# Selected down-projection weight units of the small experts multiplied straight from the loaded fp32 data, with split counters and slot rotation renumbered

A Trainium2 kernel in raw Bass, reviewed for correctness before it was run.

## The reference

~~~python
import jax, jax.numpy as jnp
from jax import lax
import numpy as np
D_MODEL = 1024
BATCH = 1
SEQ = 256
DEPTH = 2
CHUNK = 64
Q_BLOCK = 128
MLA_HEADS = 8
MLA_Q_LORA = 384
MLA_KV_LORA = 256
MLA_NOPE_DIM = 64
MLA_ROPE_DIM = 32
MLA_V_DIM = 64
ROPE_THETA = 10000.0
SWA_Q_HEADS = 8
SWA_KV_HEADS = 2
SWA_HEAD_DIM = 64
SWA_WINDOW = 128
SWA_WINDOW_CHUNKS = SWA_WINDOW // CHUNK
DENSE_FF = 2816
N_EXPERTS = 8
TOP_K = 2
EXPERT_FF = 3584
N_DENSE = (DEPTH + 1) // 2
N_MOE = DEPTH // 2
N_BRANCHES = 2
RMS_EPS = 1e-6
NEG_INF = -1e30
IN_SIZES = (
    MLA_Q_LORA,
    MLA_KV_LORA,
    MLA_ROPE_DIM,
    SWA_Q_HEADS * SWA_HEAD_DIM,
    SWA_KV_HEADS * SWA_HEAD_DIM,
    SWA_KV_HEADS * SWA_HEAD_DIM,
    N_BRANCHES * D_MODEL,
)
IN_COLS = sum(IN_SIZES)
IN_OFFSETS = [int(v) for v in np.cumsum(IN_SIZES)[:-1]]
kernel_name = "hybrid_mla_swa_sink_moe_streaming"
def rms_norm(x, g):
    xf = x.astype(jnp.float32)
    y = xf * lax.rsqrt(jnp.mean(xf * xf, axis=-1, keepdims=True) + RMS_EPS)
    return (y * g.astype(jnp.float32)).astype(x.dtype)
def rope_tables(seq_len):
    inv_freq = 1.0 / (ROPE_THETA ** (np.arange(0, MLA_ROPE_DIM, 2, dtype=np.float32) / MLA_ROPE_DIM))
    ang = np.arange(seq_len, dtype=np.float32)[:, None] * inv_freq[None, :]
    return jnp.asarray(np.cos(ang)), jnp.asarray(np.sin(ang))
def apply_rope(x, cos, sin):
    half = x.shape[-1] // 2
    x1, x2 = x[..., :half], x[..., half:]
    cos = cos.astype(x.dtype)
    sin = sin.astype(x.dtype)
    return jnp.concatenate([x1 * cos - x2 * sin, x1 * sin + x2 * cos], axis=-1)
def alibi_slopes(n_heads):
    return (2.0 ** (-8.0 * (np.arange(n_heads, dtype=np.float32) + 1.0) / n_heads)).astype(np.float32)
def mla_attention(q_lat, kv_lat, k_rope, g_qn, g_kvn, w_q_up, w_kv_up):
    B, S, _ = q_lat.shape
    cos, sin = rope_tables(S)
    q = (rms_norm(q_lat, g_qn) @ w_q_up).reshape(B, S, MLA_HEADS, MLA_NOPE_DIM + MLA_ROPE_DIM)
    q_nope = q[..., :MLA_NOPE_DIM]
    q_rope = apply_rope(q[..., MLA_NOPE_DIM:], cos[:, None, :], sin[:, None, :])
    kv = (rms_norm(kv_lat, g_kvn) @ w_kv_up).reshape(B, S, MLA_HEADS, MLA_NOPE_DIM + MLA_V_DIM)
    k_nope, v = kv[..., :MLA_NOPE_DIM], kv[..., MLA_NOPE_DIM:]
    k_rope = apply_rope(k_rope, cos, sin)
    scale = (MLA_NOPE_DIM + MLA_ROPE_DIM) ** -0.5
    outs = []
    for i in range(S // Q_BLOCK):
        qs, qe = i * Q_BLOCK, (i + 1) * Q_BLOCK
        s = (jnp.einsum('bqhd,bkhd->bhqk', q_nope[:, qs:qe], k_nope[:, :qe])
             + jnp.einsum('bqhr,bkr->bhqk', q_rope[:, qs:qe], k_rope[:, :qe]))
        s = s.astype(jnp.float32) * scale
        q_chunk = (qs + np.arange(Q_BLOCK)) // CHUNK
        k_chunk = np.arange(qe) // CHUNK
        mask = k_chunk[None, :] <= q_chunk[:, None]
        s = jnp.where(mask, s, NEG_INF)
        p = jax.nn.softmax(s, axis=-1).astype(v.dtype)
        outs.append(jnp.einsum('bhqk,bkhd->bqhd', p, v[:, :qe]))
    return jnp.concatenate(outs, axis=1).reshape(B, S, MLA_HEADS * MLA_V_DIM)
def shift_chunks(a, n):
    if n == 0:
        return a
    return jnp.concatenate([jnp.zeros_like(a[:, :n]), a[:, :-n]], axis=1)
def swa_attention(q, k, v, sinks):
    B, S, _ = q.shape
    NC = S // CHUNK
    W = SWA_WINDOW_CHUNKS
    G = SWA_Q_HEADS // SWA_KV_HEADS
    q = q.reshape(B, NC, CHUNK, SWA_KV_HEADS, G, SWA_HEAD_DIM)
    k = k.reshape(B, NC, CHUNK, SWA_KV_HEADS, SWA_HEAD_DIM)
    v = v.reshape(B, NC, CHUNK, SWA_KV_HEADS, SWA_HEAD_DIM)
    kb = jnp.concatenate([shift_chunks(k, W - 1 - w) for w in range(W)], axis=2)
    vb = jnp.concatenate([shift_chunks(v, W - 1 - w) for w in range(W)], axis=2)
    s = jnp.einsum('bcqkgd,bcjkd->bckgqj', q, kb).astype(jnp.float32) * (SWA_HEAD_DIM ** -0.5)
    qpos = np.arange(CHUNK)
    jpos = np.arange(W * CHUNK)
    dist = np.abs((W - 1) * CHUNK + qpos[:, None] - jpos[None, :]).astype(np.float32)
    slopes = alibi_slopes(SWA_Q_HEADS).reshape(SWA_KV_HEADS, G)
    s = s - slopes[:, :, None, None] * dist
    valid = (np.arange(NC)[:, None] - (W - 1) + jpos[None, :] // CHUNK) >= 0
    s = jnp.where(valid[None, :, None, None, None, :], s, NEG_INF)
    sink = sinks.astype(jnp.float32).reshape(SWA_KV_HEADS, G)[None, None, :, :, None, None]
    m = jnp.maximum(jnp.max(s, axis=-1, keepdims=True), sink)
    p = jnp.exp(s - m)
    p = (p / (jnp.sum(p, axis=-1, keepdims=True) + jnp.exp(sink - m))).astype(v.dtype)
    o = jnp.einsum('bckgqj,bcjkd->bcqkgd', p, vb)
    return o.reshape(B, S, SWA_Q_HEADS * SWA_HEAD_DIM)
def swiglu(h, w_gate, w_up, w_down):
    return (jax.nn.silu(h @ w_gate) * (h @ w_up)) @ w_down
def moe_swiglu(h, w_router, w_gate, w_up, w_down):
    logits = (h @ w_router).astype(jnp.float32)
    top_vals, top_idx = lax.top_k(logits, TOP_K)
    top_w = jax.nn.softmax(top_vals, axis=-1)
    combine = jnp.sum(jax.nn.one_hot(top_idx, N_EXPERTS, dtype=jnp.float32) * top_w[..., None], axis=-2)
    combine = combine.astype(h.dtype)
    y = jnp.zeros_like(h)
    for e in range(N_EXPERTS):
        y = y + combine[..., e:e + 1] * swiglu(h, w_gate[e], w_up[e], w_down[e])
    return y
def setup_inputs(seed: int = 0) -> dict:
    key = jax.random.key(seed)
    ks = jax.random.split(key, 32)
    f32 = jnp.float32
    def nrm(k, shape, fan_in):
        return jax.random.normal(k, shape, f32) * (fan_in ** -0.5)
    def gain(k, shape):
        return 1.0 + 0.1 * jax.random.normal(k, shape, f32)
    return {
        "x": jax.random.normal(ks[0], (BATCH, SEQ, D_MODEL), f32),
        "g_attn_norm": gain(ks[1], (DEPTH, D_MODEL)),
        "w_in": nrm(ks[2], (DEPTH, D_MODEL, IN_COLS), D_MODEL),
        "b_gate": 0.1 * jax.random.normal(ks[3], (DEPTH, N_BRANCHES * D_MODEL), f32),
        "g_q_norm": gain(ks[4], (DEPTH, MLA_Q_LORA)),
        "w_q_up": nrm(ks[5], (DEPTH, MLA_Q_LORA, MLA_HEADS * (MLA_NOPE_DIM + MLA_ROPE_DIM)), MLA_Q_LORA),
        "g_kv_norm": gain(ks[6], (DEPTH, MLA_KV_LORA)),
        "w_kv_up": nrm(ks[7], (DEPTH, MLA_KV_LORA, MLA_HEADS * (MLA_NOPE_DIM + MLA_V_DIM)), MLA_KV_LORA),
        "sinks": jax.random.normal(ks[8], (DEPTH, SWA_Q_HEADS), f32),
        "w_br_mla": nrm(ks[9], (DEPTH, MLA_HEADS * MLA_V_DIM, D_MODEL), MLA_HEADS * MLA_V_DIM),
        "w_br_swa": nrm(ks[10], (DEPTH, SWA_Q_HEADS * SWA_HEAD_DIM, D_MODEL), SWA_Q_HEADS * SWA_HEAD_DIM),
        "w_out": nrm(ks[11], (DEPTH, D_MODEL, D_MODEL), D_MODEL),
        "g_ffn_norm": gain(ks[12], (DEPTH, D_MODEL)),
        "dense_w_gate": nrm(ks[13], (N_DENSE, D_MODEL, DENSE_FF), D_MODEL),
        "dense_w_up": nrm(ks[14], (N_DENSE, D_MODEL, DENSE_FF), D_MODEL),
        "dense_w_down": nrm(ks[15], (N_DENSE, DENSE_FF, D_MODEL), DENSE_FF),
        "w_router": nrm(ks[16], (N_MOE, D_MODEL, N_EXPERTS), D_MODEL),
        "moe_w_gate": nrm(ks[17], (N_MOE, N_EXPERTS, D_MODEL, EXPERT_FF), D_MODEL),
        "moe_w_up": nrm(ks[18], (N_MOE, N_EXPERTS, D_MODEL, EXPERT_FF), D_MODEL),
        "moe_w_down": nrm(ks[19], (N_MOE, N_EXPERTS, EXPERT_FF, D_MODEL), EXPERT_FF),
        "g_final": gain(ks[20], (D_MODEL,)),
    }
def reference(x, g_attn_norm, w_in, b_gate, g_q_norm, w_q_up, g_kv_norm, w_kv_up, sinks,
              w_br_mla, w_br_swa, w_out, g_ffn_norm, dense_w_gate, dense_w_up, dense_w_down,
              w_router, moe_w_gate, moe_w_up, moe_w_down, g_final):
    for l in range(DEPTH):
        h = rms_norm(x, g_attn_norm[l])
        proj = h @ w_in[l]
        q_lat, kv_lat, k_rope, q_swa, k_swa, v_swa, gate_pre = jnp.split(proj, IN_OFFSETS, axis=-1)
        o_mla = mla_attention(q_lat, kv_lat, k_rope, g_q_norm[l], g_kv_norm[l], w_q_up[l], w_kv_up[l])
        o_swa = swa_attention(q_swa, k_swa, v_swa, sinks[l])
        gates = jax.nn.sigmoid((gate_pre + b_gate[l]).astype(jnp.float32)).astype(x.dtype)
        g_mla, g_swa = gates[..., :D_MODEL], gates[..., D_MODEL:]
        merged = g_mla * (o_mla @ w_br_mla[l]) + g_swa * (o_swa @ w_br_swa[l])
        x = x + merged @ w_out[l]
        h = rms_norm(x, g_ffn_norm[l])
        if l % 2 == 0:
            i = l // 2
            x = x + swiglu(h, dense_w_gate[i], dense_w_up[i], dense_w_down[i])
        else:
            i = l // 2
            x = x + moe_swiglu(h, w_router[i], moe_w_gate[i], moe_w_up[i], moe_w_down[i])
    return rms_norm(x, g_final)
_drawn_inputs = setup_inputs
def setup_inputs(seed=0):
    import zlib
    import numpy as np
    out = dict(_drawn_inputs(seed))
    spreads = {}
    factors = {'g_q_norm': 3.485, 'sinks': 2.873}
    for name, (base, spread) in spreads.items():
        noise = np.random.default_rng([zlib.crc32(name.encode()), seed]).standard_normal(out[name].shape)
        drawn = base * np.exp(spread * noise) if base else spread * noise
        out[name] = __import__('jax').numpy.asarray(drawn.astype(out[name].dtype))
    for name, factor in factors.items():
        out[name] = (out[name] * factor).astype(out[name].dtype)
    return out
~~~

## The kernel before

This version passed the check below.

Parts that the change does not touch are left out, as marked.

~~~python
from contextlib import ExitStack
import concourse.bass as bass
from concourse import mybir
F32 = mybir.dt.float32
F32R = mybir.dt.float32r
I32 = mybir.dt.int32
ALU = mybir.AluOpType
ACT = mybir.ActivationFunctionType
AX = mybir.AxisListType.X
P = 128
D = 1024
SEQ = 256
NB = SEQ // P
KD = D // P
DEPTH = 2
CHUNK = 64
HEADS = 8
NOPE, ROPE, VD = 64, 32, 64
QK = NOPE + ROPE
HALF = ROPE // 2
Q_LORA, KV_LORA = 384, 256
KQ, KKV = Q_LORA // P, KV_LORA // P
SW_KV, SW_D = 2, 64
FF = 2816
NE = 8
EFF = 3584
EPS = 1e-6
MLA_SCALE = float(QK) ** -0.5
SWA_SCALE = float(SW_D) ** -0.5
SLOPES = [2.0 ** (-8.0 * (h + 1.0) / HEADS) for h in range(HEADS)]
C_KV = Q_LORA
C_KR = C_KV + KV_LORA
C_QS = C_KR + ROPE
C_KS = C_QS + HEADS * SW_D
C_VS = C_KS + SW_KV * SW_D
C_GATE = C_VS + SW_KV * SW_D
PROJ = [(0, 512), (512, 512), (1024, C_GATE - 1024)]
UNIT = 2048
HALVED = 2
R = 6
S, SE = 3, 4
N = 512
def group_at(j):
    return 0 if j == 0 else 4 + 6 * (j - 1)
def down_at(j, groups):
    return 8 + 6 * j if j < groups - 1 else 4 + 6 * (groups - 1)
EG = EFF // N
EU = 6 * EG
DG = -(-FF // N)
assert EU % R == 0 and EU % S == 0
K_COS = 0
K_SIN = K_COS + NB * HALF
K_DIST = K_SIN + NB * HALF
K_IDENT = K_DIST + SEQ
K_BEFORE = K_IDENT + P
K_IOTA = K_BEFORE + P
K_LOWER = K_IOTA + SEQ
K_KEY = K_LOWER + NE * NE
K_SPARE = K_KEY + NE
K_FOLD = K_SPARE + 2 * NB
K_ALL = K_FOLD + P
SPARE = NE * P
SMALL = P // 2
SMALL_AT = (1, 3, 5)
G_LAYER = KD + KQ + KKV + KD
G_ATTN, G_Q, G_KV, G_FFN = 0, KD, KD + KQ, KD + KQ + KKV
FILLS = []
for kind in range(2):
    for b in range(NB):
        per = 4 // (b + 1)
        step = 1 + kind
        FILLS += [(kind, b, list(range(h + r, h + r + step * per, step)))
                  for h in range(0, HEADS, step * per) for r in range(step)]
NF = len(FILLS)
LAST = [max(f for f, x in enumerate(FILLS) if x[:2] == (kind, b)) for kind in range(2) for b in range(NB)]
MLA_FILLS = sum(x[0] == 0 for x in FILLS)
EXPS = [sum(len(x[2]) for x in FILLS[:f + 1]) for f in range(NF)]
AUG = QK + NB
QT_FILLS = 8
def trunk(nc, x, w_in, b_gate, w_q_up, w_kv_up, sinks, w_br_mla, w_br_swa, w_out, dense_w_gate, dense_w_up,
          dense_w_down, w_router, moe_w_gate, moe_w_up, moe_w_down, g_final, x_turned, gain_columns, consts,
          mask_rows, out, by_slot, rows_out):
    units = []
    at = {}
    def rows(w, k0, kt, c0, n):
        units.append((w[k0 * P:(k0 + kt) * P, c0:c0 + n].rearrange("(k p) n -> p k n", p=P), kt, n))
    for l in range(DEPTH):
        at[l, "in"] = len(units)
        for c0, n in PROJ:
            rows(w_in[l], 0, 4, c0, n)
            rows(w_in[l], 4, 4, c0, n)
        at[l, "gate0"] = len(units)
        rows(w_in[l], 0, 4, C_GATE, N)
        rows(w_in[l], 4, 4, C_GATE, N)
        at[l, "q"] = len(units)
        for i in range(2):
            rows(w_q_up[l], 0, KQ, i * 4 * QK, 4 * QK)
        at[l, "kv"] = len(units)
        rows(w_kv_up[l], 0, KKV, 0, D)
        at[l, "gate"] = len(units)
        for g in range(1, 4):
            rows(w_in[l], 0, 4, C_GATE + g * N, N)
            rows(w_in[l], 4, 4, C_GATE + g * N, N)
        at[l, "br"] = len(units)
        for w in (w_br_mla, w_br_swa):
            for n in range(2):
                rows(w[l], 0, 4, n * N, N)
        at[l, "out"] = len(units)
        for h in range(2):
            for n in range(2):
# ... lines 111 to 124 left out
    UM = len(units)
    assert UM == at[1, "ffn"]
    with ExitStack() as ctx:
# ... lines 128 to 137 left out
        def sem(name):
            return ctx.enter_context(nc.semaphore(name))
# ... lines 140 to 239 left out
        A = [ctx.enter_context(nc.psum_tensor(f"A{i}", [P, N], F32)) for i in range(4)]
        T = [ctx.enter_context(nc.psum_tensor(f"T{i}", [P, N], F32)) for i in range(2)]
        DN = [ctx.enter_context(nc.psum_tensor(f"DN{i}", [P, N], F32)) for i in range(2)]
        TB = T + DN
# ... lines 244 to 269 left out
        NORM_AT = {0: 1, 2: 2, 1: 3, 3: 4, 4: 6}
# ... lines 271 to 297 left out
        lmax_ready, lexp_done = sem("lmax_ready"), sem("lexp_done")
        routed, selected, comb_ready = sem("routed"), sem("selected"), sem("comb_ready")
        picked, gathered = sem("picked"), sem("gathered")
        he_hi, he_lo = sem("he_hi"), sem("he_lo")
        cw_T, cw_out = sem("cw_T"), sem("cw_out")
        zero_set, zero_landed = sem("zero_set"), sem("zero_landed")
        weighed, scattered, he_landed = sem("weighed"), sem("scattered"), sem("he_landed")
        rows_landed_out, weights_known, back_landed = sem("rows_out"), sem("weights_known"), sem("back_landed")
        pool_own = sem("pool_own")
        ordered = sem("ordered")
        gate_out, folded, low_out = sem("gate_out"), sem("folded"), sem("low_out")
        oe_full, oe_act, oe_dve = sem("oe_full"), sem("oe_act"), sem("oe_dve")
        last_full, last_added, last_squared = sem("last_full"), sem("last_added"), sem("last_squared")
        X_DENSE = 4 + 4 * DG
        X_AGAIN = 4 + 2 * NB
        def times(e, per):
            return 0 if e is None else e * per
        def spreads(n, e):
            return 1 if n == 0 else e + 2
        def spreads_here(n, e):
            return n > 0 or e == NE - 1
        SLOTS = [(UM + i) % S for i in range(S)] + [S]
        def in_main(u):
            return UM <= u < UM + NE * EU
        def split_slot(u, e=None):
            s = SLOTS[(u - UM + times(e, EU)) % SE] if in_main(u) else u % S
            return (whi[:, s, :], wlo[:, s, :]) if s < S else (whi_more[:], wlo_more[:])
        def split_hi(act, u, e=None):
            n = UNIT if u >= UM else units[u][1] * units[u][2]
            act.wait_ge(raw_landed[u % R], 16 * (u // R + 1) + times(e, 16 * EU // R))
            g = u - UM + times(e, EU) if in_main(u) else None
            if g is not None and g >= SE:
                act.wait_ge(unit_used, UM + g - SE + 1)
            elif g == S:
                act.wait_ge(unit_used, UM)
            elif u >= S:
                act.wait_ge(unit_used, u - S + 1 + times(e, EU))
            nc.scalar.activation(split_slot(u, e)[0][:, :n], raw[:, u % R, :n], ACT.Copy).then_inc(hi_done, 1)
        def split_lo(dve, u, e=None):
            n = UNIT if u >= UM else units[u][1] * units[u][2]
            dve.wait_ge(hi_done, u + 1 + times(e, EU))
            hi, lo = split_slot(u, e)
            nc.vector.tensor_tensor(lo[:, :n], raw[:, u % R, :n], hi[:, :n].bitcast(F32), ALU.subtract
                                    ).then_inc(lo_done, 1)
        class Lead:
            def __init__(self, eng, split, first, last, e=None):
                self.eng, self.split, self.next, self.last, self.e = eng, split, first, last, e
            def to(self, u):
                while self.next < min(u, self.last):
                    self.split(self.eng, self.next, self.e)
                    self.next += 1
        def split_tile(u, kk, n, c0=0, width=None, e=None):
            a = kk * n + c0
            b = a + (n if width is None else width)
            hi, lo = split_slot(u, e)
            return hi[:, a:b], lo[:, a:b]
        def product(o, hi, lo, wh, wl, start, stop):
            nc.tensor.matmul(o, hi, wh, start=start, stop=False)
            nc.tensor.matmul(o, hi, wl, start=False, stop=False)
            return nc.tensor.matmul(o, lo, wh, start=False, stop=stop)
        def stacked(o, hi_lo, wh, wl, start, stop):
            nc.tensor.matmul(o, hi_lo, wh, start=start, stop=False)
            return nc.tensor.matmul(o, hi_lo, wl, start=False, stop=stop)
        def vm(b, n):
            return pj[:, b, n * 4 * VD:(n + 1) * 4 * VD].rearrange("p (h d) -> p h d", h=4)
        def qk_target(i):
            if i < 4:
                return qT[0:QK, 2 * i:2 * i + 2, :].rearrange("p h t -> p (h t)"), QK, N, MLA_SCALE
            return kT[0:QK, 2 * i - 8:2 * i - 6, :].rearrange("p h t -> p (h t)"), QK, N, 1.0
        BR = [[A[:2], A[2:]], [DN, T]]
        MB = A[:2] + T
        KV = [A[:2], DN]
        QB = T + A[:2] + T + DN
        QT_ORDER = [0, 1, 4, 5, 2, 3, 6, 7]
        OUT = [DN, A[2:]]
        COUNTS = [A[2]] + DN
        def is_small(n, e):
            return n == 0 and e in SMALL_AT
        def folds(e, j):
            return EG * SMALL_AT.index(e) + j + 1
        def narrow(bank):
            return bank[:, :4 * SMALL].rearrange("p (k t) -> p k t", k=4)
        def turned_bank(j):
            return T[1] if j == EG else T[(j - 1) % 2]
        def turned(j, b):
            return T[b] if j < DG else A[2 + b]
        def down_order(j):
            if j < DG:
                return [(b, h, [DN, T][b][h]) for b in range(NB) for h in range(2)]
            return [(b, h, A[2 * b + h]) for h in range(2) for b in range(NB)]
        block = ctx.enter_context(nc.Block())
        @block.sync
        def _(sp):
            def load_half(u, src, n, half, landed):
                sp.dma_start(raw[:, u, half * 2 * n:(half + 1) * 2 * n].rearrange("p (k n) -> p k n", k=2),
                             src[:, 2 * half:2 * half + 2, :]).then_inc(landed, 16)
            def load_turned(i, k0, k1):
                c = slice(0 if k0 == 0 else KD + k0 * SEQ, KD + k1 * SEQ)
                sp.dma_start(xT[:, c], x_turned[:, c]).then_inc(turned_landed[i], 16)
            def load(u, dst_u, src, kt, n, e=None):
                if u >= R:
                    sp.wait_ge(lo_done, u - R + 1 + times(e, EU))
                sp.dma_start(raw[:, dst_u, :kt * n].rearrange("p (k n) -> p k n", k=kt), src
                             ).then_inc(raw_landed[dst_u], 16)
            for u, (src, kt, n) in enumerate(units):
                if u == 0:
                    load_turned(0, 0, 2)
                if u < HALVED:
                    load_half(u, src, n, 0, first_landed[u])
                    if u == 0:
                        load_turned(1, 2, 4)
                    load_half(u, src, n, 1, raw_landed[u])
                    if u == 0:
                        load_turned(2, 4, KD)
                else:
                    load(u, u % R, src, kt, n)
                if u == 2:
                    sp.dma_start(xs[:], x[0].rearrange("(b p) d -> p b d", p=P)).then_inc(x_landed, 16)
                if u == 4:
                    sp.dma_start(cst[:], consts).then_inc(const_landed, 16)
                if u == 10:
                    sp.wait_ge(zero_set, 1)
                    sp.dma_start(by_slot[0:SPARE, :].rearrange("(e p) d -> p e d", p=P),
                                 zero[:].unsqueeze(1).broadcast_to([P, NE, D])).then_inc(zero_landed, 16)
            def expert_loads(base, e, which):
                gate, up, dn = (w[bass.ds(which, 1)].rearrange("a u p k n -> p (a u) k n")
                                for w in (moe_w_gate, moe_w_up, moe_w_down))
                i = 0
                def take(src, kt, n):
                    nonlocal i
                    load(base + i, (base + i) % R, src, kt, n, e)
                    i += 1
                for j in range(EG + 1):
# ... lines 431 to 437 left out
            expert_loads(UM, 0, 0)
            sp.wait_ge(ordered, 1)
            for e in range(1, NE):
                expert_loads(UM, e, sp.value_load(expert_at[0:1, e:e + 1], min_val=0, max_val=NE - 1))
            sp.wait_ge(routed, 1)
            more = sp.value_load(flag[0:1, 0:1], min_val=0, max_val=1)
            with sp.If(more > 0):
                with sp.Fori(0, NE) as e:
                    expert_loads(UM + NE * EU, e, e)
            for b in range(NB):
                sp.wait_ge(rows_ready, NB + b + 1)
                sp.dma_start(out[0, b * P:(b + 1) * P, :], gout[:, b, :]).then_inc(out_landed, 16)
            sp.wait_ge(out_landed, 16 * NB)
        @block.scalar
        def _(act):
# ... lines 453 to 478 left out
            def first_high(u, half, landed, signal):
                act.wait_ge(landed, 16)
                c = slice(half * 2 * N, (half + 1) * 2 * N)
                nc.scalar.activation(whi[:, u, c], raw[:, u, c], ACT.Copy).then_inc(signal, 1)
            act.dma_start(gcol[:], gain_columns).then_inc(gain_landed, 16)
            def split_head(base, e):
                Lead(act, split_hi, base, base + S, e).to(base + S)
            act.wait_ge(ones_set, 2)
            nc.scalar.activation(st[:, 14:15], eps[:], ACT.Square)
            for l in range(DEPTH):
# ... lines 489 to 508 left out
                for g, (c0, n) in enumerate(PROJ):
                    u = at[l, "in"] + 2 * g + 1
                    lead.to(u + 3)
                    act.wait_ge(unit_used, u + 1)
                    act.wait_ge(norm_inv, NORM_AT[l])
                    nc.scalar.activation(pj[:, 0, c0:c0 + n], A[2 * (g % 2)][:, :n], ACT.Copy,
# ... lines 515 to 546 left out
                for i in range(2):
                    u = at[l, "q"] + i
                    lead.to(u + 3)
                    act.wait_ge(unit_used, u + 1)
                    nc.scalar.activation(qn[:, 0, 4 * i:4 * i + 4, :], [A, DN][i][0][:, :4 * QK], ACT.Copy,
                                         scale=st[:, 4:5]).then_inc(up_act[l], 1)
                lead.to(at[l, "kv"] + 3)
                act.wait_ge(unit_used, at[l, "kv"] + 1)
                for n in range(2):
                    kv = A[n][:].rearrange("p (h c) -> p h c", h=4)
# ... lines 557 to 624 left out
                if l == 0:
                    u0 = at[0, "ffn"]
                    for j in range(DG + 1):
# ... lines 628 to 630 left out
                        if j < DG:
                            act.wait_ge(unit_used, u + 2)
                            for b in range(NB):
                                if j:
# ... lines 635 to 681 left out
            def tokens_high(i, n, e, bank, w=P):
                act.wait_ge(gathered, 2 * n + i + 1 + e * 2)
                for kk in range(4):
                    k = 4 * i + kk
                    c = G_LAYER + G_FFN + k
                    nc.scalar.activation(heTh[:, k, :w], bank[:, kk * P:kk * P + w], ACT.Copy,
                                         scale=gcol[:, c:c + 1]).then_inc(he_hi, 1)
            def expert(base, n, e, following):
                few = is_small(n, e)
                ahead = Lead(act, split_hi, base, base + EU + (S if following else 0), e)
                ahead.next += S
                for j in range(EG + 1):
# ... lines 694 to 713 left out
                    if j < EG:
                        act.wait_ge(unit_used, u + 2 + e * EU)
                        if few:
                            nc.scalar.activation(av[:, j % 2], A[j % 2][:], ACT.Copy).then_inc(gate_out, 1)
# ... lines 718 to 729 left out
                if few:
                    act.wait_ge(oe_dve, e)
                    act.wait_ge(unit_used, base + EU + e * EU)
                    nc.scalar.activation(pT[:SMALL, 0, :], DN[0][SMALL:, :], ACT.Copy).then_inc(low_out, 1)
                    nc.scalar.activation(pT[:SMALL, 1, :], DN[1][SMALL:, :], ACT.Copy).then_inc(oe_act, 1)
                else:
                    if n == 0 and e:
                        act.wait_ge(rows_landed_out, 16 * e)
                    act.wait_ge(unit_used, base + EU + e * EU)
                    nc.scalar.activation(oe[:, 0:N], DN[0][:], ACT.Copy).then_inc(oe_act, 1)
            def head(n, e):
                for i in range(2):
# ... lines 742 to 769 left out
            with act.Else():
                act.wait_ge(unit_used, UM + NE * EU)
                with act.Fori(0, NE) as e:
                    split_head(UM + NE * EU, e)
# ... lines 774 to 778 left out
        def _(dve):
# ... lines 780 to 812 left out
            for l in range(DEPTH):
# ... lines 814 to 824 left out
                for g, (c0, n) in enumerate(PROJ):
                    u = at[l, "in"] + 2 * g + 1
                    lead.to(u + 3)
                    dve.wait_ge(unit_used, u + 1)
                    nc.vector.tensor_scalar(pj[:, 1, c0:c0 + n], A[2 * (g % 2) + 1][:, :n], st[:, 13:14], None,
                                            ALU.mult).then_inc(proj_dve[l], 1)
# ... lines 831 to 860 left out
                def gate_add(g):
                    u = at[l, "gate0"] + 1 if g == 0 else at[l, "gate"] + 2 * g - 1
                    dve.wait_ge(unit_used, u + 1)
                    dve.wait_ge(bg_landed[g % 2], 16 * (2 * l + g // 2 + 1))
                    for b in range(NB):
# ... lines 866 to 873 left out
                for i in range(2):
                    u = at[l, "q"] + i
                    lead.to(u + 3)
                    dve.wait_ge(unit_used, u + 1)
                    nc.vector.tensor_scalar(qn[:, 1, 4 * i:4 * i + 4, :], [A, DN][i][1][:, :4 * QK].rearrange(
                        "p (h c) -> p h c", h=4), st[:, 5:6], None, ALU.mult).then_inc(up_dve[l], 1)
# ... lines 880 to 884 left out
                lead.to(at[l, "kv"] + 3)
                dve.wait_ge(unit_used, at[l, "kv"] + 1)
                for n in range(2):
                    kv = KV[1][n][:].rearrange("p (h c) -> p h c", h=4)
# ... lines 889 to 974 left out
                for kind in range(2):
                    for n in range(2):
# ... lines 977 to 984 left out
                        lead.to(u + (2 if kind else 3))
                        dve.wait_ge(unit_used, u + 1)
                        dve.wait_ge(gate_ready[l], 4 * n + 4)
                        c = slice(n * N, (n + 1) * N)
# ... lines 989 to 999 left out
                for n in range(2):
# ... lines 1001 to 1004 left out
                    for b in range(NB):
                        if l and n and b == 0:
                            dve.wait_ge(half_out, 1)
                        else:
                            dve.wait_ge(unit_used, u + 1)
                        c = xs[:, b, n * N:(n + 1) * N]
                        nc.vector.tensor_tensor(c, OUT[n][b][:], c, ALU.add).then_inc(x_added[l], 1)
                if l == 0:
# ... lines 1013 to 1015 left out
                    for j in range(DG + 1):
# ... lines 1017 to 1027 left out
                        if j < DG:
                            lead.to(u + 6)
                            dve.wait_ge(unit_used, u + 4)
                            for b in range(NB):
                                dve.wait_ge(silu_done[0], NB * j + b + 1)
# ... lines 1033 to 1039 left out
                        for g in {0: [], DG - 1: [], DG: [DG - 1, DG]}.get(j, [j]):
                            if g == DG:
                                lead.to(at[1, "in"] + 1)
                            for i, (b, h, bank) in enumerate(down_order(g)):
                                if i == 3:
                                    dve.wait_ge(unit_used, u0 + down_at(g - 1, DG) + (2 if g < DG else m // SEQ))
                                else:
                                    dve.wait_ge(down_done, 3 * (g - 1) + i + 1)
# ... lines 1048 to 1160 left out
            def add_back(b, r):
# ... lines 1162 to 1164 left out
                nc.vector.scalar_tensor_tensor(xs[:, b, :], back[b][:, r, :], back_w[:, r, b:b + 1], xs[:, b, :],
                                               ALU.mult, ALU.add).then_inc(x_added[1], 1)
            def tokens_low(i, n, e, bank, few=False):
                dve.wait_ge(he_hi, 8 * n + 4 * i + 4 + e * 8)
                w = SMALL if few else P
# ... lines 1170 to 1175 left out
            def add_spread(b, banks, full, value, added):
                for h in range(2):
                    dve.wait_ge(full, value + h)
                    c = xs[:, b, h * N:(h + 1) * N]
                    nc.vector.tensor_tensor(c, banks[h][:], c, ALU.add).then_inc(added, 1)
            def expert(base, n, e, following):
                few = is_small(n, e)
                ahead = Lead(dve, split_lo, base, base + EU + (S if following else 0), e)
                ahead.next += S
                for j in range(EG + 1):
# ... lines 1186 to 1202 left out
                    if j < EG:
                        ahead.to(u + (7 if j < EG - 1 else 6))
                        dve.wait_ge(unit_used, u + 4 + e * EU)
                        dve.wait_ge(silu_done[1], EG * n + j + 1 + e * EG)
                        nc.vector.tensor_tensor(av[:, j % 2], A[2 + j % 2][:], sg[:, j % 2], ALU.mult
# ... lines 1208 to 1216 left out
                if few:
                    dve.wait_ge(low_out, SMALL_AT.index(e) + 1)
                    done(nc.vector.tensor_tensor(oe[:SMALL, :N], DN[0][:SMALL, :], pT[:SMALL, 0, :], ALU.add))
                    dve.wait_ge(oe_act, e + 1)
                    nc.vector.tensor_tensor(oe[:SMALL, N:], DN[1][:SMALL, :], pT[:SMALL, 1, :], ALU.add
                                            ).then_inc(oe_dve, 1)
                else:
                    dve.wait_ge(unit_used, base + EU + e * EU)
                    nc.vector.tensor_copy(oe[:, N:], DN[1][:]).then_inc(oe_dve, 1)
            for i in range(2):
                tokens_low(i, 0, 0, T[i])
# ... lines 1228 to 1263 left out
        def _(pe):
# ... lines 1265 to 1274 left out
            def block_of(u, b, kt0, kt, total, n, hi, lo, bank, border=None):
                if b == 0:
                    pe.wait_ge(lo_done, u + 1)
                for kk in range(kt):
                    k = kt0 + kk
# ... lines 1280 to 1284 left out
                if b == NB - 1:
                    last.then_inc(unit_used, 1)
            def columns(u, kt0, kt, total, n, hi, lo, banks, border=None):
                for b in range(NB):
# ... lines 1289 to 1292 left out
            def first_unit(u, n):
                for half in range(2):
                    pe.wait_ge(norm_lo, split_of(0, 4 * u + 2 * half + 2))
                    if u + half == 0:
                        stir(5)
                    pe.wait_ge(lo_done if half else first_lo, u + 1)
                    for b in range(NB):
                        for kk in range(2):
                            k = 4 * u + 2 * half + kk
                            wh, wl = split_tile(u, 2 * half + kk, n)
                            last = product(A[b][:, :n], hTh[:, k, b * P:(b + 1) * P], hTl[:, k, b * P:(b + 1) * P],
                                           wh, wl, k == 0, k == KD - 1)
                last.then_inc(unit_used, 1)
            pe.wait_ge(ones_set, 1)
            stir(12)
            for l in range(DEPTH):
# ... lines 1309 to 1362 left out
                u = at[l, "kv"]
                pe.wait_ge(lo_done, u + 1)
                pe.wait_ge(up_act[l], 1)
                pe.wait_ge(up_dve[l], 1)
                for b in range(NB):
# ... lines 1368 to 1370 left out
                    for n in range(2):
                        for k in range(KKV):
                            wh, wl = split_tile(u, k, D, n * N, N)
                            last = product(KV[b][n][:], latTh[:, KQ + k, b * P:(b + 1) * P],
                                           latTl[:, KQ + k, b * P:(b + 1) * P], wh, wl, k == 0, k == KKV - 1)
                last.then_inc(unit_used, 1)
                half_unit(0)
                for i in range(QT_FILLS):
# ... lines 1379 to 1502 left out
                if l == 0:
# ... lines 1504 to 1517 left out
                    for j in range(DG + 1):
# ... lines 1519 to 1536 left out
                        if j:
# ... lines 1538 to 1540 left out
                            for r in range(kt // 2):
                                pe.wait_ge(lo_done, ud + r + 1)
                                for i, (b, h, bank) in enumerate(down_order(j)):
                                    for kk in range(2):
# ... lines 1545 to 1548 left out
                                    if i == 3:
                                        last.then_inc(unit_used, 1)
                                    elif k == kt - 1:
                                        last.then_inc(down_done, 1)
# ... lines 1553 to 1565 left out
            def logits(h, b):
# ... lines 1567 to 1571 left out
                if h:
                    last.then_inc(logits_done, 1)
            pe.wait_ge(lo_done, UM)
            last_projected(0, range(4)).then_inc(half_out, 1)
            pe.wait_ge(x_added[1], 2)
# ... lines 1577 to 1580 left out
            turn_rows(1, 0)
            last_projected(1, range(2, 4)).then_inc(unit_used, 1)
            pe.wait_ge(wr_gained, 2)
            logits(0, 0)
# ... lines 1585 to 1592 left out
            stir(6)
            nc.tensor.matmul(c1, ones[:], mask[:, 0, :], start=True, stop=False)
            pe.wait_ge(mask_ready, 2)
            nc.tensor.matmul(c1, before, mask[:, 1, :], start=False, stop=True).then_inc(counted, 1)
            nc.tensor.matmul(call, ones[:], mask[:, 0, :], start=True, stop=False)
            nc.tensor.matmul(call, ones[:], mask[:, 1, :], start=False, stop=True).then_inc(counted, 1)
            def gather(i, n, e):
                pe.wait_ge(picked, 2 * spreads(n, e))
                for kk in range(4):
                    k = 4 * i + kk
                    for b in range(NB):
                        last = nc.tensor.matmul(T[i][:, kk * P:(kk + 1) * P], xn[:, b, k * P:(k + 1) * P],
                                                pick[:, b], start=b == 0, stop=b == NB - 1)
                last.then_inc(gathered, 1)
            def turn_tokens(i, e):
                pe.wait_ge(he_landed, 16 * e)
                for kk in range(4):
                    k = 4 * i + kk
                    last = nc.tensor.transpose(T[0][:, kk * P:(kk + 1) * P], he[:, k * P:(k + 1) * P], ident)
                last.then_inc(gathered, 1)
            def spread(b, banks, full):
                for h in range(2):
                    nc.tensor.matmul(banks[h][:], cwT[:, b * P:(b + 1) * P], oe[:, h * N:(h + 1) * N],
                                     start=True, stop=True).then_inc(full, 1)
            def expert(base, n, e, following):
                few = is_small(n, e)
                def products(u, h, bank, border=False):
                    pe.wait_ge(lo_done, u + 1 + e * EU)
                    for kk in range(4):
                        k = 4 * h + kk
                        if border:
                            pe.wait_ge(he_lo, 8 * n + k + 1 + e * 8)
                        wh, wl = split_tile(u, kk, N, e=e)
                        if few:
                            last = stacked(bank[:], heTh[:, k, :], wh, wl, k == 0, k == KD - 1)
                        else:
                            last = product(bank[:], heTh[:, k, :], heTl[:, k, :], wh, wl, k == 0, k == KD - 1)
                    last.then_inc(unit_used, 1)
                def fold(j):
                    pe.wait_ge(gate_out, folds(e, j))
                    nc.tensor.matmul(A[j % 2][:], both, av[:, j % 2], start=True, stop=True).then_inc(folded, 1)
                def turn_gated(j):
                    q = (j - 1) % 2
                    pe.wait_ge(ff_ready[1], EG * n + j + e * EG)
                    if j == 2 and spreads_here(n, e):
                        pe.wait_ge(cw_out, spreads(n, e))
                    if j > 2:
                        pe.wait_ge(ff_lo[1], EG * n + j - (2 if j < EG else 1) + e * EG)
                    for k in range(4):
                        if few:
                            last = nc.tensor.matmul(turned_bank(j)[:, k * SMALL:(k + 1) * SMALL],
                                                    av[:, q, k * P:(k + 1) * P], both[:, :SMALL], start=True, stop=True)
                        else:
                            last = nc.tensor.transpose(turned_bank(j)[:, k * P:(k + 1) * P], av[:, q, k * P:(k + 1) * P],
                                                       ident)
                    last.then_inc(ff_T[1], 1)
                for j in range(EG + 1):
                    u = base + group_at(j)
                    if j < EG:
                        if j >= 2:
                            pe.wait_ge(silu_done[1], EG * n + j - 1 + e * EG)
                        for h in range(2):
                            products(u + h, h, A[j % 2], j == 0)
                    if j:
                        q = (j - 1) % 2
                        if j < EG:
                            turn_gated(j)
                    if j == 1 and spreads_here(n, e):
                        pe.wait_ge(weighed, NB * spreads(n, e))
                        for b in range(NB):
                            last = nc.tensor.transpose(T[1][:, b * P:(b + 1) * P], cw[:, b], ident)
                        last.then_inc(cw_T, 1)
                    if following and j == EG:
                        pe.wait_ge(he_lo, 8 * n + 12 + e * 8)
                        turn_tokens(1, e + 1)
                    if j < EG:
                        if j >= 2:
                            pe.wait_ge(ff_ready[1], EG * n + j - 1 + e * EG)
                        for h in range(2):
                            products(u + 2 + h, h, A[2 + j % 2])
                            if few and h == 0:
                                fold(j)
                    if following and j == EG - 1:
                        pe.wait_ge(ff_lo[1], EG * n + EG - 2 + e * EG)
                        turn_tokens(0, e + 1)
                    if j:
                        if n == 0 and e and j == 1:
                            pe.wait_ge(oe_act, e)
                            pe.wait_ge(oe_dve, e)
                        pe.wait_ge(ff_lo[1], EG * n + j + e * EG)
                        ud = base + down_at(j - 1, EG)
                        for i in range(2):
                            pe.wait_ge(lo_done, ud + i + 1 + e * EU)
                            for kk in range(2):
                                k = 2 * i + kk
                                for h in range(2):
                                    wh, wl = split_tile(ud + i, kk, D, h * N, N, e)
                                    if few:
                                        last = stacked(DN[h][:], aTh[:, q, k, :], wh, wl,
                                                       j == 1 and k == 0, j == EG and k == 3)
                                        continue
                                    last = product(DN[h][:], aTh[:, q, k, :], aTl[:, q, k, :], wh, wl,
                                                   j == 1 and k == 0, j == EG and k == 3)
                            last.then_inc(unit_used, 1)
                            if j == EG - 1 and i == 0:
                                turn_gated(EG)
            def head(n, e):
                for i in range(2):
                    gather(i, n, e)
            for b in range(NB):
                pe.wait_ge(rows_ready, b + 1)
            head(0, 0)
            for e in range(NE):
                expert(UM, 0, e, e < NE - 1)
            pe.wait_ge(oe_act, NE)
            pe.wait_ge(oe_dve, NE)
            for b in range(NB):
                spread(b, A[2 * b:], last_full)
            more = pe.value_load(flag[0:1, 0:1], min_val=0, max_val=1)
            with pe.If(more > 0):
                pe.wait_ge(last_added, 2 * NB)
                with pe.Fori(0, NE) as e:
                    head(NE, e)
                    expert(UM + NE * EU, NE, e, False)
                    pe.wait_ge(oe_act, NE + 1 + e)
                    pe.wait_ge(oe_dve, NE + 1 + e)
                    for b in range(NB):
                        spread(b, DN, oe_full)
                        pe.wait_ge(x_added[1], X_AGAIN + 2 * b + 2 + e * 4)
        @block.gpsimd
# ... lines 1723 to 1788 left out
_INS = ["x", "w_in", "b_gate", "w_q_up", "w_kv_up", "sinks", "w_br_mla", "w_br_swa", "w_out", "dense_w_gate",
# ... lines 1790 to 1805 left out
LAID = {"moe_w_gate": units_of_columns, "moe_w_up": units_of_columns, "moe_w_down": units_of_rows}
# ... lines 1807 to 1833 left out
def kernel(**inputs):
# ... lines 1835 to 1839 left out
    for name in _INS:
        a = LAID.get(name, np.ascontiguousarray)(np.asarray(inputs[name]))
        arrays[f"in_{name}"] = a
        args.append(nc.dram_tensor(f"in_{name}", a.shape, F32, kind="ExternalInput").ap())
    arrays["in_x_turned"] = turned_input(inputs["x"], inputs["g_attn_norm"])
    args.append(nc.dram_tensor("in_x_turned", (P, KD + KD * SEQ), F32, kind="ExternalInput").ap())
    arrays["in_gain_columns"] = columns_of_gains(*(inputs[f"g_{n}_norm"] for n in ("attn", "q", "kv", "ffn")))
    args.append(nc.dram_tensor("in_gain_columns", (P, DEPTH * G_LAYER), F32, kind="ExternalInput").ap())
    arrays["shape_constants"] = shape_constants()
    args.append(nc.dram_tensor("shape_constants", (P, K_ALL), F32, kind="ExternalInput").ap())
    arrays["shape_mask_rows"] = shape_mask_rows()
    args.append(nc.dram_tensor("shape_mask_rows", (NB, 2, SEQ), F32, kind="ExternalInput").ap())
    args.append(nc.dram_tensor("out", (1, SEQ, D), F32, kind="ExternalOutput").ap())
    args.append(nc.dram_tensor("tokens_by_slot", (SPARE + 2 * NB * P, D), F32).ap())
    args.append(nc.dram_tensor("outputs_by_slot", (SPARE - P, D), F32).ap())
# ... lines 1855 to 1858 left out
~~~

## The change

In the small experts (positions 1, 3 and 5 of the main pass), four of the 42 weight units skip the split into a float32r high and low part. The PE multiplies those units directly as fp32 from the `raw` ring against the stacked activations. This saves ScalarE and VectorE one pass each per unit. The `hi_done` and `lo_done` counts, the four-slot rotation of split weights and the reload waits are renumbered to count only units that are really split.

~~~diff
--- before.py
+++ after.py
@@ -61,8 +61,10 @@
 K_ALL = K_FOLD + P
 SPARE = NE * P
 SMALL = P // 2
 SMALL_AT = (1, 3, 5)
+WHOLE = [e * EU + down_at(j, EG) + 1 for e in SMALL_AT for j in (0, 2, 4, 5)]
+SPLIT = [g for g in range(NE * EU) if g not in WHOLE]
 G_LAYER = KD + KQ + KKV + KD
 G_ATTN, G_Q, G_KV, G_FFN = 0, KD, KD + KQ, KD + KQ + KKV
 FILLS = []
 for kind in range(2):
@@ -318,34 +320,44 @@
             return n > 0 or e == NE - 1
         SLOTS = [(UM + i) % S for i in range(S)] + [S]
         def in_main(u):
             return UM <= u < UM + NE * EU
+        def is_whole(u, e=None):
+            return u < UM + NE * EU and u + times(e, EU) - UM in WHOLE
+        def split_before(u, e=None):
+            if u >= UM + NE * EU:
+                return u - len(WHOLE) + times(e, EU)
+            u += times(e, EU)
+            return u if u < UM else UM + sum(g < u - UM for g in SPLIT)
+        def raw_there(u, e=None):
+            return 16 * (u // R + 1) + times(e, 16 * EU // R)
         def split_slot(u, e=None):
-            s = SLOTS[(u - UM + times(e, EU)) % SE] if in_main(u) else u % S
+            s = SLOTS[(split_before(u, e) - UM) % SE] if in_main(u) else u % S
             return (whi[:, s, :], wlo[:, s, :]) if s < S else (whi_more[:], wlo_more[:])
         def split_hi(act, u, e=None):
             n = UNIT if u >= UM else units[u][1] * units[u][2]
-            act.wait_ge(raw_landed[u % R], 16 * (u // R + 1) + times(e, 16 * EU // R))
-            g = u - UM + times(e, EU) if in_main(u) else None
+            act.wait_ge(raw_landed[u % R], raw_there(u, e))
+            g = split_before(u, e) - UM if in_main(u) else None
             if g is not None and g >= SE:
-                act.wait_ge(unit_used, UM + g - SE + 1)
+                act.wait_ge(unit_used, UM + SPLIT[g - SE] + 1)
             elif g == S:
                 act.wait_ge(unit_used, UM)
             elif u >= S:
                 act.wait_ge(unit_used, u - S + 1 + times(e, EU))
             nc.scalar.activation(split_slot(u, e)[0][:, :n], raw[:, u % R, :n], ACT.Copy).then_inc(hi_done, 1)
         def split_lo(dve, u, e=None):
             n = UNIT if u >= UM else units[u][1] * units[u][2]
-            dve.wait_ge(hi_done, u + 1 + times(e, EU))
+            dve.wait_ge(hi_done, split_before(u, e) + 1)
             hi, lo = split_slot(u, e)
             nc.vector.tensor_tensor(lo[:, :n], raw[:, u % R, :n], hi[:, :n].bitcast(F32), ALU.subtract
                                     ).then_inc(lo_done, 1)
         class Lead:
             def __init__(self, eng, split, first, last, e=None):
                 self.eng, self.split, self.next, self.last, self.e = eng, split, first, last, e
             def to(self, u):
                 while self.next < min(u, self.last):
-                    self.split(self.eng, self.next, self.e)
+                    if not is_whole(self.next, self.e):
+                        self.split(self.eng, self.next, self.e)
                     self.next += 1
         def split_tile(u, kk, n, c0=0, width=None, e=None):
             a = kk * n + c0
             b = a + (n if width is None else width)
@@ -395,9 +407,14 @@
                 c = slice(0 if k0 == 0 else KD + k0 * SEQ, KD + k1 * SEQ)
                 sp.dma_start(xT[:, c], x_turned[:, c]).then_inc(turned_landed[i], 16)
             def load(u, dst_u, src, kt, n, e=None):
                 if u >= R:
-                    sp.wait_ge(lo_done, u - R + 1 + times(e, EU))
+                    if u >= UM + NE * EU:
+                        sp.wait_ge(lo_done, u - R + 1 - len(WHOLE) + times(e, EU))
+                    elif is_whole(u - R, e):
+                        sp.wait_ge(unit_used, u - R + 1 + times(e, EU))
+                    else:
+                        sp.wait_ge(lo_done, split_before(u - R, e) + 1)
                 sp.dma_start(raw[:, dst_u, :kt * n].rearrange("p (k n) -> p k n", k=kt), src
                              ).then_inc(raw_landed[dst_u], 16)
             for u, (src, kt, n) in enumerate(units):
                 if u == 0:
@@ -1616,9 +1633,9 @@
                                      start=True, stop=True).then_inc(full, 1)
             def expert(base, n, e, following):
                 few = is_small(n, e)
                 def products(u, h, bank, border=False):
-                    pe.wait_ge(lo_done, u + 1 + e * EU)
+                    pe.wait_ge(lo_done, split_before(u, e) + 1)
                     for kk in range(4):
                         k = 4 * h + kk
                         if border:
                             pe.wait_ge(he_lo, 8 * n + k + 1 + e * 8)
@@ -1630,8 +1647,17 @@
                     last.then_inc(unit_used, 1)
                 def fold(j):
                     pe.wait_ge(gate_out, folds(e, j))
                     nc.tensor.matmul(A[j % 2][:], both, av[:, j % 2], start=True, stop=True).then_inc(folded, 1)
+                def whole_down(u, i, q):
+                    pe.wait_ge(raw_landed[u % R], raw_there(u, e))
+                    for kk in range(2):
+                        k = 2 * i + kk
+                        for h in range(2):
+                            c = kk * D + h * N
+                            last = nc.tensor.matmul(DN[h][:], aTh[:, q, k, :].bitcast(F32), raw[:, u % R, c:c + N],
+                                                    start=False, stop=u == base + EU - 1 and kk == 1)
+                    last.then_inc(unit_used, 1)
                 def turn_gated(j):
                     q = (j - 1) % 2
                     pe.wait_ge(ff_ready[1], EG * n + j + e * EG)
                     if j == 2 and spreads_here(n, e):
@@ -1681,9 +1707,12 @@
                             pe.wait_ge(oe_dve, e)
                         pe.wait_ge(ff_lo[1], EG * n + j + e * EG)
                         ud = base + down_at(j - 1, EG)
                         for i in range(2):
-                            pe.wait_ge(lo_done, ud + i + 1 + e * EU)
+                            if is_whole(ud + i, e):
+                                whole_down(ud + i, i, q)
+                                continue
+                            pe.wait_ge(lo_done, split_before(ud + i, e) + 1)
                             for kk in range(2):
                                 k = 2 * i + kk
                                 for h in range(2):
                                     wh, wl = split_tile(ud + i, kk, D, h * N, N, e)
~~~

## The check

The check is the build for the chip, then a run in the instruction-level simulator with its race detector on. The run must end, and the outputs must be finite and agree with the reference within bounds. The ways it can end:

A. it passes
B. a data race: two accesses to the same memory (SBUF, PSUM or DRAM) that nothing orders, a PSUM bank conflict among them
C. a semaphore race: a wait that different increments can meet, or an increment or clear that is not ordered with a wait and can change what the wait sees
D. deadlock or hang: instructions wait on each other for ever, whether the build finds the cycle, the simulator stops, or the run times out
E. NaN or inf turns up in an output or on the way
F. wrong values: finite, but they differ from the reference by more than the check allows
G. a read of memory that was never written or still holds another tile's data, or an access out of bounds
H. the build refuses the kernel: no space, an operand or instruction that the hardware rules do not allow, or a check of the builder such as low-precision accumulation
I. the chip stops the program with an error

## The review, before the run

**Which units.** `EG` is 7 and `EU` is 42. `down_at(j, EG) + 1` for j = 0, 2, 4, 5 gives local units 9, 21, 33 and 39, so there are 12 whole units in three experts. All are the `i == 1` half of a down pair. None is a group's first or last matmul, so `start=False` and the always-false `stop` are right. `turn_gated(EG)` hangs on `i == 0` of unit 38, so the `continue` does not skip it.

**Counts.** Take expert 1, local unit 10. Units 0 to 8 and 10 have been split, so `hi_done` and `lo_done` reach UM+52. `split_before` gives UM+51, plus 1, and the waits match. `unit_used` still counts every unit, because `whole_down` ends in `last.then_inc(unit_used, 1)`. After local unit 9 it is UM+52, which is the wait the load of unit 15 uses (`u - R + 1 + times(e, EU)`). Loads whose `u - R` falls in the previous expert have `e * EU` added before the comparison, so they resolve correctly.

**Optional second pass.** All 12 whole units lie before it. `u - len(WHOLE) + times(e, EU)` is therefore exact in the load, split and product waits. `is_whole` short-circuits before it touches the loop register.

**`raw` ring.** The DMA writes it and the PE now reads it. `pe.wait_ge(raw_landed[u % R], raw_there(u, e))` orders the write before the read. EU/R = 7, so the slot and the 112-per-expert offset agree with the loader. The overwriting load of u+6 waits for `unit_used` past u. Only one DMA per `raw_landed` semaphore is in flight, so no other increment can meet the wait.

**Split slots.** Split index g reuses the slot of g-4, and `UM + SPLIT[g - SE] + 1` waits for exactly that unit. For local 10 that is unit 5. The PE's own `lo_done` wait orders the VectorE read of the high part before that. First use of the fourth slot still waits for UM.

**Deadlock.** The new reload wait is later than the old one: the PE's use of u instead of its split. Splitting u+6 already waited for unit u+2 to be used, because of the four slots, so this adds nothing. For the pair 33 and 39, load 39 waits for 33, while split 40 waits for 35. Load 45 waits for 39, while split 45 waits for 41. All other split waits are equal or weaker.

**Orderings formerly carried by `lo_done`.** A whole unit touches only `raw`, `aTh[:, q]` and `DN`. The preceding `i == 0` unit already accumulates in `DN`, and `ff_lo` was waited for before the pair. Reuse of `aTh` two groups later follows `ff_T`, which the PE raises after the earlier down matmuls in program order. After unit 39, `turn_tokens(1, e + 1)` has its own `he_lo` wait. The visible A, T and `DN` reuse waits (`silu_done`, `ff_ready`, `ff_lo`, `oe_act`, `oe_dve` among them) are explicit and unchanged.

**Layout and dtype.** `c = kk * D + h * N` equals the offset in `split_tile`. Both operands are fp32: `aTh` through `bitcast(F32)`, and `raw` as the source of the fp32 subtract. N = 512 fills one PSUM bank, which is the limit on the Trainium skill's PSUM page. That page ties accumulation to flags and written bits, so following float32r matmuls with fp32 ones in one group only adds.

**Numerics.** Rows 0–63 receive hi·w and rows 64–127 receive lo·w, and the existing tail adds them. This is at least as accurate as hi·wh + hi·wl. Every column of `aTh` that is read was already read by `stacked`.

**Least trust.** Some omitted line could still wait on `lo_done` or `hi_done` with the old numbering inside or after the main pass, and would then hang. Every visible wait has been converted or lies before UM. Second comes the builder's acceptance of an fp32 view of `aTh` beside float32r matmuls in one group.

Chances: A 0.89, B 0.03, C 0.01, D 0.03, E 0.005, F 0.015, G 0.005, H 0.01, I 0.005.

Forecast: A

## The result

The version passed the check. It also gave the right result on a Trainium2 chip.

## Which parts matter

Each of these was run through the same check:

- the change without its part at lines 347 to 399 (from `self.split(self.eng, self.next, self.e)`) of the kernel before: failed with a data race ("RaceCondition: Single-core race (core 0) / READ(raw_49) without proper synchronization with prior op WRITE(raw_49) that updates raw_landed5 to 368, but this READ only waited on raw_landed5 >= 352. The prior op is SDMA packets on HWDGE queue of SP (qSPDynamicHW) engines 0,1,2,3,4,5,6,7,8,9,10,11,12,13,14,15 (#145 on engine 0). / Prior Instruction I-463 :  SP DMACopy out=[dt.float32@raw_49_set+10240:[[12288, 128], [1, 2048]], R64[SP_bcreg0_lo:SP_bcreg0_hi]] in=[dt.float32@in_moe_w_gate_set:R[SP_tmp_461][[2048, 128], [1, 2048]], R64[SP_bcreg0_lo:SP_bcreg0_h")
- the change without its part at lines 1634 to 1685 (from `def turn_gated(j):`) of the kernel before: deadlocked ("DeadlockException: Deadlock detected! / simulate(): machine quiescent with 30 timeline(s) still parked — deadlock: /   core 0 I-10586: parked on DeviceAcquire { device: Engine { engine: PE, component: WAIT_STAGE }, role: OTHER, parts: DeviceParts { mask: 65535, mode: 0 } }")

## Why

The change has three pieces of bookkeeping to keep in step: the counts `hi_done`/`lo_done`, the four split slots, and the six-slot `raw` ring. Each one holds by a line that can be counted out.

**Counts of split units.** Whole units no longer raise `hi_done` or `lo_done`, because `Lead.to` skips them with `if not is_whole(self.next, self.e)`. Every wait therefore has to count only split units, and `split_before(u, e) + 1` does that in `split_lo`, in `products`, in the down branch and, for unit `u - R`, in the main-pass branch of `load`.

The first part-removal run shows how tight this is. It drops both the skip in `Lead.to` and the new wait in `load`, so all units are split while `split_lo` still waits by the reduced count.

- Slot 5 receives units 5, 11, and so on, 16 counts each. The value 368 is its 23rd landing, unit 137, and 352 is unit 131.
- From the printed parts, UM counts to 85: 25 units per layer plus 35 dense units. This assumes the left-out lines add four output units per layer and, as the group offsets imply, 35 dense units.
- Unit 137 is then local unit 10 of expert 1, a gate unit. That agrees with `in_moe_w_gate_set` in the report. It is also the first unit after the first whole unit, local 9.
- For unit 137 `split_before` gives UM+51 = 136, so `split_lo` waits for `hi_done` 137. With the skip missing, unit 136's own high split already supplies that count.
- VectorE can then read `raw` for unit 137 with only the landing of unit 131 behind it.

The report does not name the reader's engine. `split_lo` is the reader whose wait fits. With the skip present, the 137th `hi_done` increment comes from unit 137 itself.

**The PE's side.** The second removal takes out `whole_down` and the down branch's new wait, and the run deadlocks. The PE then waits for `ud + i + 1 + e * EU`, which counts units that are no longer split.

With four split slots, splitting can reach at most `split_before(u) + 4` while the PE stands before unit u. The next unit's `split_hi` waits for u in `unit_used`.

After four whole units, local unit 40 of expert 1 asks for `split_before(u) + 5`. The PE's wait comes first in its code, and its own `unit_used` increment for that unit comes after it. So the PE waits on a `lo_done` that cannot come until the PE has passed. This is the latest possible point. The printed message names one of 30 parked timelines, an instruction waiting to acquire the PE's `WAIT_STAGE`, so the exact trip is not settled.

**The `raw` ring.** The PE now reads `raw` directly, ordered after the DMA by `pe.wait_ge(raw_landed[u % R], raw_there(u, e))`. The slot's next load waits for that read through `sp.wait_ge(unit_used, u - R + 1 + times(e, EU))`. Waiting there on `lo_done`, by the old count or by `split_before(u - R, e) + 1`, would have left the PE's read unordered with the overwriting DMA (not run alone).

**Split slots.** `split_slot` rotates by split index, and `split_hi` waits for `UM + SPLIT[g - SE] + 1`, the unit that last held the slot. Rotating by split index while waiting on `g - SE` units would in places wait for the wrong unit (not run).

**Accumulation and numbers.** The whole units are local 9, 21, 33 and 39, each the second half of a down pair. None is the first or last of the `DN` group, so `start=False` is right. `c = kk * D + h * N` matches `split_tile`. The full run's outputs agreed with the reference, which closes the worry about an fp32 view of `aTh` beside float32r matmuls in one group.

**Not settled.** No run separates the skip from the load wait, or `whole_down` from the down branch's wait. Whether the optional second pass was exercised is not shown; its counts hold only by reading.

## On a chip

A simulator pass leaves open whether fp32 and float32r matmuls accumulating into one bank behave the same on silicon; the Trainium skill's PSUM page says a mistake in accumulation flags gives wrong numbers and no error. The reported Trainium2 run gave the right result, which closes that for these inputs only.

## The review in hindsight

The forecast was right. The deciding step was the count at the first place where old and new numbering differ: "Take expert 1, local unit 10." The first part-removal run fails at the unit that matches this one, by the count of UM given above, so the review worked the right spot out with numbers.

Its statement that the next `raw` load waits for `unit_used` past u was also the right thing to check, though no run isolates that line. The review named an unconverted `lo_done` wait that would hang as its least trusted place, and the second removal deadlocks in just that way. No real flaw shows; its second worry, the builder accepting the fp32 view, was left open and the run closed it.

## What to carry to other kernels

When some items stop raising a shared counter, convert every wait on that counter together with the skip, and count by hand the first item after the first skipped one. Half of such a change can fail in opposite ways: waits that count too few release early and can race, and waits that count too many hang, at the latest once the gap exceeds the buffers that can run ahead. When a new engine reads a ring directly, check that it has its own landing wait, or a wait on an engine that had one (as `split_lo` has through `hi_done`), and that the slot's next load waits for that reader.
